# A change to a kernel

A Trainium2 kernel in raw Bass. Each change is traced through the code before it is run; then its result is given, and at the end why.

## The inputs

From the reference program:

~~~python
D_MODEL = 2048
BATCH = 1
SEQ = 256
DEPTH = 2
DEC_BATCH = 8
DEC_SEQ = 4
PAST_LEN = 2048
PAGE_SIZE = 128
ATTN_WIDTH = D_MODEL // 2
HG_WIDTH = D_MODEL // 4
CONV_WIDTH = D_MODEL // 4
MIX_WIDTH = ATTN_WIDTH + HG_WIDTH + CONV_WIDTH
HEAD_DIM = 64
N_Q_HEADS = ATTN_WIDTH // HEAD_DIM
N_KV_HEADS = N_Q_HEADS // 4
Q_PER_KV = N_Q_HEADS // N_KV_HEADS
KV_WIDTH = N_KV_HEADS * HEAD_DIM
WINDOW = 128
ROPE_THETA = 500000.0
ROT_DIM = HEAD_DIM // 4
ATTN_SCALE = HEAD_DIM ** -0.5
NEG_BIG = -1e30
HG_DV = 128
HG_HEADS = HG_WIDTH // HG_DV
HG_DK = 128
HG_KEY = HG_HEADS * HG_DK
HG_CHUNK = 64
LB_TINY = 1e-30
CONV_K = 3
D_FF = -(-8 * D_MODEL // (3 * 256)) * 256
NORM_EPS = 1e-6
IN_SIZES = (ATTN_WIDTH, KV_WIDTH, KV_WIDTH,
            HG_KEY, HG_KEY, HG_WIDTH, HG_WIDTH,
            CONV_WIDTH, CONV_WIDTH, CONV_WIDTH)
IN_WIDTH = sum(IN_SIZES)
kernel_name = "hymba_swa_hgrn2_shortconv_decode_step"
_drawn_inputs = setup_inputs
def setup_inputs(seed: int = 0) -> dict:
    key = jax.random.key(seed)
    ks = jax.random.split(key, 17)
    f32 = jnp.float32
    win_buf = min(WINDOW, PAST_LEN)
    nrm = lambda k, shape, s: jax.random.normal(k, shape, f32) * s
    return {
        "x_prompt": nrm(ks[0], (BATCH, SEQ, D_MODEL), 1.0),
        "x_sample": nrm(ks[1], (DEC_BATCH, DEC_SEQ, D_MODEL), 1.0),
        "cache_attn_k": nrm(ks[2], (DEPTH, DEC_BATCH, win_buf, N_KV_HEADS, HEAD_DIM), 1.0),
        "cache_attn_v": nrm(ks[3], (DEPTH, DEC_BATCH, win_buf, N_KV_HEADS, HEAD_DIM), 1.0),
        "state_hgrn": nrm(ks[4], (DEPTH, DEC_BATCH, HG_HEADS, HG_DK, HG_DV), 0.5),
        "state_conv": nrm(ks[5], (DEPTH, DEC_BATCH, CONV_K - 1, CONV_WIDTH), 1.0),
        "w_in": nrm(ks[6], (DEPTH, D_MODEL, IN_WIDTH), D_MODEL ** -0.5),
        "attn_sink": nrm(ks[7], (DEPTH, N_Q_HEADS), 1.0),
        "hgrn_lower_bounds": nrm(ks[8], (DEPTH, HG_KEY), 0.1),
        "hgrn_norm": 1.0 + nrm(ks[9], (DEPTH, HG_HEADS, HG_DV), 0.02),
        "conv_w": nrm(ks[10], (DEPTH, CONV_K, CONV_WIDTH), CONV_K ** -0.5),
        "w_out": nrm(ks[11], (DEPTH, MIX_WIDTH, D_MODEL), MIX_WIDTH ** -0.5),
        "norm_mix": 1.0 + nrm(ks[12], (DEPTH, D_MODEL), 0.02),
        "norm_ffn": 1.0 + nrm(ks[13], (DEPTH, D_MODEL), 0.02),
        "w_gate_up": nrm(ks[14], (DEPTH, D_MODEL, 2 * D_FF), D_MODEL ** -0.5),
        "w_down": nrm(ks[15], (DEPTH, D_FF, D_MODEL), D_FF ** -0.5),
        "norm_final": 1.0 + nrm(ks[16], (D_MODEL,), 0.02),
    }
def setup_inputs(seed=0):
    import zlib
    import numpy as np
    out = dict(_drawn_inputs(seed))
    spreads = {}
    factors = {'attn_sink': 2.998, 'hgrn_norm': 6.808, 'norm_ffn': 2.948, 'norm_final': 2.899}
    for name, (base, spread) in spreads.items():
        noise = np.random.default_rng([zlib.crc32(name.encode()), seed]).standard_normal(out[name].shape)
        drawn = base * np.exp(spread * noise) if base else spread * noise
        out[name] = __import__('jax').numpy.asarray(drawn.astype(out[name].dtype))
    for name, factor in factors.items():
        out[name] = (out[name] * factor).astype(out[name].dtype)
    return out
~~~

## The kernel

This version passes the check below. Parts that the changes do not touch are left out, as marked.

~~~python
from contextlib import ExitStack
import concourse.bass as bass
from concourse import mybir
ALU = mybir.AluOpType
ACT = mybir.ActivationFunctionType
AX = mybir.AxisListType
F32 = mybir.dt.float32
F32R = mybir.dt.float32r
P = 128
D_MODEL = 2048
SEQ = 256
DEPTH = 2
DEC_BATCH, DEC_SEQ = 8, 4
SAMP = DEC_BATCH * DEC_SEQ
TOK = SEQ + SAMP
WINDOW = 128
HEAD_DIM = 64
N_Q, N_KV = 16, 4
# ... lines 19 to 22 left out
ROT_DIM, ROPE_THETA = 16, 500000.0
NORM_EPS = 1e-6
LB_TINY = 1e-30
NEG_BIG = -1e30
# ... lines 27 to 29 left out
IN_TILES = 40
SLAB_K, SLAB_N = 4, 256
# ... lines 32 to 35 left out
HQ, HF, HI, HG, Q0, Q1, KV, CB, CC, CH = (4 * i for i in range(10))
# ... lines 37 to 39 left out
UP_GROUPS = [f for f in FF_PART]
DOWN_SLABS = [KC // 2 * (f // SLAB_K) for f in FF_PART]
DOWN_GROUPS = KC // 2
SLABS = IN_SLABS + 2 * OUT_SLABS + sum(UP_SLABS) + sum(DOWN_SLABS)
# ... lines 44 to 50 stand in the diff
MASKED = (1, 2, 3, 4)
C_COS, C_SIN, C_ROT, C_ID, C_MASKP, C_HM, C_MC, C_MN, C_SM, C_VM, C_LB = range(11)
C_WIDTH = (TOK, TOK, P, P, 3 * P, P, P, SAMP, SAMP, DEC_BATCH, DEPTH * DEPTH)
C_AT = [sum(C_WIDTH[:i]) for i in range(len(C_WIDTH) + 1)]
# ... lines 55 to 57 left out
class Steps:
    def __init__(self, sem, names):
        self.sem, self.names, self.n = sem, names, 0
        self.start = len(names) + 1
    def step(self, name):
        assert self.names[self.n % len(self.names)] == name, (name, self.names[self.n % len(self.names)])
        self.n += 1
        return 1
    def at(self, trip, name):
        return trip * len(self.names) + (self.names.index(name) + 1 + self.start)
    def last(self, trip, name):
        return trip * len(self.names) + (self.names.index(name) + 2)
    def before(self, trip):
        return trip * len(self.names) + self.start
def build(nc, wstream, x_in, consts, params, conv_buf, kt_cache, v_cache, caches, s_cache,
          y_out, kp_out, vp_out, ks_out, vs_out, caches_out, hp_out, hs_out, cv_out):
    ctx = ExitStack()
    with ctx:
        def sem(name):
            return ctx.enter_context(nc.semaphore(name))
# ... lines 78 to 83 left out
        def sb(name, shape, dt=F32):
            t = nc.alloc_sbuf_tensor_at(name, shape, dt, offset=place[0])
            place[0] += size(shape)
            assert place[0] <= nc.sbuf_usable_end, (name, place[0], nc.sbuf_usable_end)
            return t
# ... lines 89 to 93 left out
        def sub(where, name, shape, dt=F32):
            t = nc.alloc_sbuf_tensor_at(name, shape, dt, offset=where[0])
            where[0] += size(shape)
            assert where[0] <= where[1], name
            return t
        cst = sb("cst", [P, C_AT[-1]])
        par = sb("par", [P, P_AT[-1]])
        mean_x = sb("mean_x", [P, P])
# ... lines 102 to 108 stand in the diff
        oml = sb("oml", [P, DEPTH * HG_HEADS])
        lbc = sb("lbc", [P, DEPTH * HG_HEADS])
        lbt = sb("lbt", [P, 4, DEPTH * HG_HEADS])
        x = sb("x", [P, KC, TOK])
        xh_at = place[0]
        xh = sb("xh", [P, KC, TOK], F32R)
        xl = sb("xl", [P, KC, TOK], F32R)
        mh = sb("mh", [P, 8, TOK], F32R)
        ml = sb("ml", [P, 8, TOK], F32R)
        rstd = sb("rstd", [P, TOK])
# ... lines 119 to 126 left out
        pj = sub(mix, "pj", [P, IN_TILES, TOK])
# ... lines 128 to 152 left out
        f = sub(u, "f", [P, TOK])
        q = sub(u, "q", [P, TOK])
        osq = sub(u, "osq", [P, TOK])
# ... lines 156 to 171 stand in the diff
        krg = sub(u, "krg", [P, TOK])
        rs_a = sub(u, "rope_sin", [P, 2, TOK])
        krx = sub(u, "krx", [P, TOK])
# ... lines 175 to 177 left out
        kct = [sub(o, f"kct{i}", [P, DEC_BATCH, WINDOW]) for i, o in enumerate(over)]
        vct = [sub(o, f"vct{i}", [P, DEC_BATCH, P]) for i, o in enumerate(over)]
        kvt = sub(t, "kvt", [P, 2, P])
        vnt = sub(t, "vnt", [SAMP, P])
        qs = sub(t, "qs", [P, DEC_BATCH, 4, DEC_SEQ])
        sst = sub(t, "sst", [P, 2, P])
        ss = sub(t, "ss", [P, 2, WINDOW + SAMP])
# ... lines 185 to 192 left out
        mb = [ctx.enter_context(nc.psum_tensor(f"mb{i}", [P, 512], F32)) for i in range(4)]
        def const(i):
            return cst[:, C_AT[i]:C_AT[i + 1]]
        cos, sin, rot, ident = const(C_COS), const(C_SIN), const(C_ROT), const(C_ID)
        def strided(view, skip, *dims):
            return bass.AP(view.tensor, view.offset + skip, [view.ap[0], *dims])
        def lev_q(i):
            return qk[:, (1, 0, 2)[i % 3], 0, :]
        def lev_k(i):
            return qk[:, (1, 0, 2)[i % 3], 1, :]
        TOT_AT = [None, 0, 144, 216, 248, 264, 272, 276]
        def lev_t(i):
            return f[:, 0:TOK] if i == 0 else tot[:, TOT_AT[i]:TOT_AT[i] + (TOK if i < 3 else SEQ) // (1 << i)]
# ... lines 206 to 210 left out
        ones_set = sem("ones_set")
# ... lines 212 to 227 left out
        gw_steps = sem("gate_product_steps")
        fh_ready = sem("ffn_hi_ready")
        fl_ready = sem("ffn_lo_ready")
# ... lines 231 to 238 stand in the diff
        ht = Steps(sem("hgrn_tensor"), ["base", "L1", "vt", "L2", "L3", "L4", "L5", "L6", "L7", "kt", "X", "hp", "ss", "out",
                                        "norm"])
        masks_made = sem("half_masks_made")
        h_load = sem("hgrn_state_loaded")
        h_store = sem("hgrn_state_stored")
        cvv = Steps(sem("conv_vector"), ["pad", "u", "us", "w0", "w1", "w2", "cm", "cms", "ml"])
        cva = Steps(sem("conv_scalar"), ["buf", "hi"])
        cvp = Steps(sem("conv_gpsimd"), ["new", "stored"])
        c_load = sem("conv_buffer_loaded")
        c_store = sem("conv_buffer_stored")
        av = Steps(sem("attn_vector"), [s for n in ROPE_ORDER for s in (f"sin{n}", f"rot{n}")]
# ... lines 250 to 254 left out
        aa = Steps(sem("attn_scalar"), ["krx", "qs", "es0", "kvt", "pT0", "es1", "ah0", "pT1", "es2", "ah1", "pT2", "es3", "ah2",
                                        "pT3", "ah3", "sst", "ses", "pts", "sah"])
        ap_ = Steps(sem("attn_gpsimd"), [f"cos{n}" for n in ROPE_ORDER] + ["vst", "stored"])
        at = Steps(sem("attn_tensor"), [f"R{n}" for n in ROPE_ORDER]
# ... lines 259 to 297 left out
        def _(a):
# ... lines 299 to 304 left out
            def hi(n4, s):
# ... lines 306 to 308 left out
                a.activation(whi[slot][:], raw[slot][:], ACT.Copy).then_inc(hi_ready, 1)
# ... lines 310 to 319 left out
            def sigmoids(T, h, used):
                for name, dst, src, sgn in (("sig_f", sig_f, HF, 1.0), ("sig_nf", sig_nf, HF, -1.0),
# ... lines 322 to 324 left out
                    a.activation(dst[:], pj[:, bass.ds(src + h, 1), :].rearrange("p o t -> p (o t)"), ACT.Sigmoid,
                                 scale=sgn).then_inc(hs.sem, hs.step(name))
            def hgrn(T, h, l, last):
                for _ in range(4):
                    yield
# ... lines 330 to 336 stand in the diff
                    def used(name):
                        if name == "sig_g":
                            a.wait_ge(hp.sem, hp.at(T, "gate"))
# ... lines 340 to 346 left out
                a.wait_ge(hv.sem, hv.at(T, "e4"))
                a.wait_ge(ht.sem, ht.at(T, "L7"))
                a.activation(AT[0:32, 0:3:2, 32:64], two(mb[2][0:32, 0:256])[:, :, 32:64], ACT.Copy)
                a.activation(AT[64:96, 0:3:2, 96:128], two(mb[2][64:96, 0:256])[:, :, 96:128], ACT.Copy)
                a.activation(AT[0:64, 0:3:2, 64:128], two(mb[2][0:64, 256:512])[:, :, 64:128], ACT.Copy)
# ... lines 352 to 363 stand in the diff
                a.wait_ge(ht.sem, ht.at(T, "out"))
                a.activation(osq[:], mb[0][:, 0:TOK], ACT.Square).then_inc(ha.sem, ha.step("osq"))
                a.activation(osb[:], mb[0][:, 0:TOK], ACT.Copy).then_inc(ha.sem, ha.step("osb"))
                a.activation(one_col[:, 0:1], eps[:], ACT.Sqrt)
                yield
                a.wait_ge(ht.sem, ht.at(T, "norm"))
                a.activation(osq[:], mb[3][:, 0:TOK], ACT.Sqrt, bias=eps[:]).then_inc(ha.sem, ha.step("root"))
                yield
                a.wait_ge(hv.sem, hv.at(T, "o2"))
                apart(a)
                a.activation(mh[:, bass.ds(h, 1), :].rearrange("p o t -> p (o t)"), osb[:], ACT.Copy
                             ).then_inc(ha.sem, ha.step("mh"))
                a.wait_ge(ha.sem, ha.at(T, "hp"))
                a.dma_start(hp_out[bass.ds(T, 1)].rearrange("o d e -> d (o e)"), s2[:]).then_inc(h_store, 16)
                a.wait_ge(hv.sem, hv.at(T, "ssb"))
                a.dma_start(hs_out[bass.ds(T, 1)].rearrange("o d b e -> d (o b) e"), s0[:]).then_inc(h_store, 16)
                yield
            def conv(T):
# ... lines 382 to 392 left out
                a.activation(ah[:, 0:4, :], pj[:, CB:CB + 4, :], ACT.Copy).then_inc(cva.sem, cva.step("hi"))
                yield
            def attn(T, gg, l):
# ... lines 396 to 399 left out
                def exps(u):
                    a.wait_ge(av.sem, av.at(T, f"ds{u}"))
# ... lines 402 to 413 left out
                def out_hi(u):
                    a.wait_ge(at.sem, at.at(T, f"pv{u}"))
                    a.activation(out[:, 4 + u, 0:SEQ], mb[2][:, 0:SEQ], ACT.Copy).then_inc(aa.sem, aa.step(f"ah{u}"))
# ... lines 417 to 419 left out
                a.activation(krx[64:128, :], krg[0:64, :], ACT.Copy).then_inc(aa.sem, aa.step("krx"))
                yield
                a.wait_ge(av.sem, av.at(T, "rot3"))
                for g in range(2):
                    for i in range(4):
                        half = 64 * (i % 2)
# ... lines 426 to 432 left out
                a.activation(vnt[:], mb[3][0:SAMP, 0:P], ACT.Copy).then_inc(aa.sem, aa.step("kvt"))
# ... lines 434 to 447 left out
                a.activation(sst[:, 1, :], mb[1][:, 0:P], ACT.Copy).then_inc(aa.sem, aa.step("sst"))
# ... lines 449 to 461 left out
                a.activation(out[:, 4:8, SEQ:TOK], asb[:], ACT.Copy).then_inc(aa.sem, aa.step("sah"))
# ... lines 463 to 469 left out
            def ffn_part(l, n4, g, part):
                def pair(i):
# ... lines 472 to 479 left out
                    apart(a)
                    a.activation(fh[:, bass.ds(2 * i, 2), :], fa[:], ACT.Copy).then_inc(fh_ready, 1)
                if part == 0:
# ... lines 483 to 489 stand in the diff
            a.activation(lbt[:, 2, :], lbt[:, 1, :], ACT.Exp).then_inc(lb_exp, 1)
            for j in range(KC // 2):
                if j % 2 == 0:
                    hi(0, j // 2)
                a.wait_ge(x_loaded[j // 2], 16)
                for c in range(2 * j, 2 * j + 2):
                    m = a.activation(xh[:, c, :], x[:, c, :], ACT.Copy, scale=par[:, P_AT[P_GAIN] + c:P_AT[P_GAIN] + c + 1])
# ... lines 497 to 561 left out
        def _(v):
# ... lines 563 to 591 left out
            def out_proj(bank, tile):
                for c in range(2):
                    m = v.tensor_tensor(pj[:, bass.ds(tile + c, 1), :].rearrange("p o t -> p (o t)"),
                                        gp[2 * bank + c][:, 0:TOK], rstd[:], ALU.mult)
                m.then_inc(group_out, 1)
            def out_add(bank, j):
                for c in range(2):
                    xc = x[:, bass.ds(2 * j + c, 1), :].rearrange("p o t -> p (o t)")
                    m = v.tensor_tensor(xc, gp[2 * bank + c][:, 0:TOK], xc, ALU.add)
                m.then_inc(group_out, 1)
            def half_masks(l):
                for i in MASKED:
                    b = ident.rearrange("p (b j) -> p b j", j=2 * HALVES[i])[:, :, 0:HALVES[i]]
# ... lines 605 to 617 stand in the diff
                v.tensor_scalar(lev_k(1)[:, 1:TOK:2], sig_nf[:, 1:TOK:2], oml[:, bass.ds(T, 1)], None, ALU.mult
                                ).then_inc(ho.sem, ho.step("k"))
                v.wait_ge(hs.sem, hs.at(T, "sig_q"))
                v.scalar_tensor_tensor(q[:], pj[:, bass.ds(HQ + h, 1), :].rearrange("p o t -> p (o t)"), HG_SCALE,
                                       sig_q[:], ALU.mult, ALU.mult).then_inc(ho.sem, ho.step("q"))
                v.wait_ge(hs.sem, hs.at(T, "sig_f"))
                v.tensor_scalar(f[:], sig_f[:], oml[:, bass.ds(T, 1)], lbc[:, bass.ds(T, 1)], ALU.mult, ALU.add
# ... lines 625 to 627 left out
                v.tensor_tensor(lev_q(1), q[:], f[:], ALU.mult).then_inc(ho.sem, ho.step("qf"))
                v.wait_ge(ho.sem, ho.at(T, "qf"))
                first = lev_q(1)
                v.tensor_tensor(strided(first, 1, (TOK - 1, 2), (2, TOK // 2)),
                                strided(first, 1, (3 * TOK - 1, 2), (2, TOK // 2)),
                                strided(f[:], 0, (1, 2), (2, TOK // 2)), ALU.mult).then_inc(ho.sem, ho.step("l1"))
            def level(T, i):
                v.wait_ge(hv.sem, hv.at(T, f"l{i}")) if i > 1 else v.wait_ge(ho.sem, ho.at(T, "l1"))
                h = 1 << i
                n = (TOK if i == 1 else SEQ) // (2 * h)
                old, new, t_ = lev_q(i), lev_q(i + 1), lev_t(i)
                v.tensor_tensor(lev_t(i + 1), t_[:, 0:2 * ((TOK if i == 1 else SEQ) // (2 * h)):2],
                                t_[:, 1:2 * ((TOK if i == 1 else SEQ) // (2 * h)):2], ALU.mult)
                v.tensor_tensor(strided(new, h, (TOK - h, 2), (2 * h, n), (1, h)),
                                strided(old, h, (TOK - h, 2), (2 * h, n), (1, h)),
                                strided(t_, 0, (1, 2), (2, n), (0, h)), ALU.mult)
                v.tensor_copy(strided(new, 0, (TOK + h, 2), (2 * h, n), (1, h)),
                              strided(old, 0, (TOK + h, 2), (2 * h, n), (1, h))).then_inc(hv.sem, hv.step(f"l{i + 1}"))
            def whole(T):
                v.wait_ge(hv.sem, hv.at(T, "l7"))
                v.tensor_scalar(lev_k(8)[:, 0:P], lev_k(7)[:, 0:P], lev_t(7)[:, 1:2], None, ALU.mult)
                v.tensor_copy(lev_k(8)[:, P:SEQ], lev_k(7)[:, P:SEQ]).then_inc(hv.sem, hv.step("l8"))
            def near(T, i, bank):
                h = HALVES[i]
                n = P // (2 * h)
                v.wait_ge(ht.sem, ht.at(T, f"L{i}"))
                apart(v)
                v.copy_predicated(AT[:, 0:3:2, :].rearrange("p m (b j) -> p m b j", b=n)[:, :, :, h:2 * h],
                                  half_mask[i][:].bitcast(mybir.dt.uint32).unsqueeze(1).unsqueeze(3)
                                  .to_broadcast([P, 2, n, h]),
                                  mb[bank][:, 0:256].rearrange("p (m b j) -> p m b j", m=2, b=n)[:, :, :, h:2 * h]
                                  ).then_inc(hv.sem, hv.step(f"e{i}"))
            def hgrn(T, h, l, last):
                v.wait_ge(hv.sem, hv.before(T))
# ... lines 662 to 668 stand in the diff
                yield
                v.wait_ge(ht.sem, ht.at(T, "base"))
                level(T, 2)
                yield
                yield
                v.tensor_tensor(strided(AT[:, 0, :], 0, (2 * P, 2), (2, P // 2), (1, 2)),
                                strided(mb[0][:], 0, (P, 2), (2, P // 2), (2 * P + 1, 2)),
                                strided(const(C_HM), 0, (0, 2), (2, P // 2), (1, 2)), ALU.mult
# ... lines 677 to 725 stand in the diff
                v.wait_ge(hv.sem, hv.at(T, "ri"))
                v.scalar_tensor_tensor(osb[:], osb[:], pcol(P_HN, T), osq[:], ALU.mult, ALU.mult
                                       ).then_inc(hv.sem, hv.step("o1"))
                v.wait_ge(hv.sem, hv.at(T, "o1"))
# ... lines 730 to 736 stand in the diff
                                mh[:, bass.ds(h, 1), :].rearrange("p o t -> p (o t)").bitcast(F32), ALU.subtract
                                ).then_inc(hv.sem, hv.step("ml"))
                yield
            def conv(T):
# ... lines 741 to 744 left out
                v.wait_ge(ap_.sem, ap_.at(T * 2 + 1, "vst"))
# ... lines 746 to 780 left out
                v.tensor_tensor(al[:, 0:4, :], pj[:, CB:CB + 4, :], ah[:, 0:4, :].bitcast(F32), ALU.subtract
                                ).then_inc(cvv.sem, cvv.step("ml"))
                yield
            def attn(T, gg, l):
# ... lines 785 to 802 left out
                def scores(u):
# ... lines 804 to 811 left out
                    v.tensor_reduce(s_[:, 0, 2:4], w[:, :, P:3 * P], AX.X, ALU.max).then_inc(av.sem, av.step(f"mx{u}"))
# ... lines 813 to 816 left out
                    v.tensor_tensor(both(5), both(0), sink, ALU.max).then_inc(av.sem, av.step(f"mm{u}"))
                    v.wait_ge(av.sem, av.at(T, f"mm{u}"))
                    v.tensor_scalar(s_[:, 1, :], s_[:, 5, :], -1.0, None, ALU.mult).then_inc(av.sem, av.step(f"nm{u}"))
                    v.wait_ge(av.sem, av.at(T, f"nm{u}"))
                    v.tensor_tensor(both(2), both(1), sink, ALU.add).then_inc(av.sem, av.step(f"ds{u}"))
                def probs(u):
                    s_, w = st[u % 2], sc[u % 2]
                    v.wait_ge(aa.sem, aa.at(T, f"es{u}"))
                    v.tensor_tensor(s_[:, 0, :], s_[:, 3, :], s_[:, 4, :], ALU.add).then_inc(av.sem, av.step(f"den{u}"))
# ... lines 826 to 862 left out
                v.wait_ge(at.sem, at.at(T, "ss"))
# ... lines 864 to 870 left out
                v.tensor_reduce(sts[:, 0, :], ss[:], AX.X, ALU.max).then_inc(av.sem, av.step("smx"))
# ... lines 872 to 877 left out
                v.tensor_tensor(sts[:, 2, :], sts[:, 1, :], sink, ALU.add).then_inc(av.sem, av.step("sds"))
                yield
                v.wait_ge(aa.sem, aa.at(T, "ses"))
                v.tensor_tensor(sts[:, 0, :], sts[:, 3, :], sts[:, 4, :], ALU.add).then_inc(av.sem, av.step("sden"))
# ... lines 882 to 889 left out
                for g in range(2):
                    for half in range(2):
                        rows = mb[1][64 * g:64 * g + 64, 0:P].rearrange("p (b i t) -> p i b t", b=DEC_BATCH, i=4)
# ... lines 893 to 962 left out
            for l in range(DEPTH):
# ... lines 964 to 979 left out
                    lower_bounds()
                else:
                    in_groups(0)
# ... lines 983 to 989 stand in the diff
                def head(h, last):
                    fill = hgrn(l * HG_HEADS + h, h, l, last)
                    next(fill)
# ... lines 993 to 1049 left out
                if c % 4 == 3:
                    m.then_inc(y_ready, 1)
        @block.gpsimd
        def _(e):
# ... lines 1054 to 1060 stand in the diff
            PER = 1 + KC
            def squares_start(tn):
                e.memset(acc2[:], 0.0).then_inc(sq_new, 1)
            def squares(tn, j):
                xs = x[:, bass.ds(2 * j, 2), :] if not isinstance(j, int) else x[:, 2 * j:2 * j + 2, :]
                apart(e)
                e.tensor_tensor(sq2[:], xs, xs, ALU.mult).then_inc(sq_new, 1)
                e.wait_ge(sq_new, tn * PER + 2 * j + 2)
                e.tensor_tensor(acc2[:], acc2[:], sq2[:], ALU.add).then_inc(sq_new, 1)
                e.wait_ge(sq_new, tn * PER + 2 * j + 3)
            def hgrn(T, h, l):
                e.wait_ge(group_out, hgrn_in(l))
# ... lines 1073 to 1080 stand in the diff
                rows = bass.ds(T * CACHE_PART, CACHE_PART)
                e.dma_start(caches_out[rows], caches[rows, DEC_SEQ:, :]).then_inc(cache_moved, 16)
                e.dma_start(s0[:], s_cache[bass.ds(T, 1)].rearrange("o d b e -> d (o b) e")).then_inc(h_load, 16)
                e.wait_ge(hs.sem, hs.at(T, "sig_g"))
                apart(e)
                e.tensor_tensor(gate[:], pj[:, bass.ds(HG + h, 1), :].rearrange("p o t -> p (o t)"), sig_g[:], ALU.mult
                                ).then_inc(hp.sem, hp.step("gate"))
                e.wait_ge(ha.sem, ha.at(T, "vt"))
# ... lines 1089 to 1096 stand in the diff
                apart(e)
                e.dma_start(cbuf[:], conv_buf[bass.ds(T, 1)].rearrange("o p c j -> p (o c) j")).then_inc(c_load, 16)
                e.wait_ge(cvv.sem, cvv.at(T, "us"))
# ... lines 1100 to 1106 left out
                e.dma_start(cv_out[bass.ds(T, 1)].rearrange("o p c j -> p (o c) j"), cnew[:]).then_inc(c_store, 16)
                e.wait_ge(c_store, T * 16 + 16)
                e.sem_inc(cvp.sem, cvp.step("stored"))
            def attn(T, gg, l):
# ... lines 1111 to 1124 left out
                e.tensor_copy(vst_a[:], pj[:, bass.ds(gg + (KV + 2), 1), :].rearrange("p o t -> p (o t)")
                              ).then_inc(ap_.sem, ap_.step("vst"))
# ... lines 1127 to 1131 left out
                e.dma_start(kct[gg][:], kt_cache[bass.ds(T, 1)].rearrange("o p b s -> p (o b) s")).then_inc(a_load[0], 16)
                e.dma_start(vct[gg][:], v_cache[bass.ds(T, 1)].rearrange("o s b d -> s (o b) d")).then_inc(a_load[1], 16)
                for src, prompt, sample in ((krg, kp_out, ks_out), (vst_a, vp_out, vs_out)):
                    e.wait_ge(ap_.sem, ap_.at(T, "vst"))
# ... lines 1136 to 1150 left out
            for j in range(KC // 2):
# ... lines 1152 to 1154 left out
                e.tensor_tensor(acc2[:], acc2[:], (sq2, gs)[j % 2][:], ALU.add).then_inc(sq_added, 1)
# ... lines 1156 to 1200 left out
        def _(t):
# ... lines 1202 to 1204 left out
            def group(n4, s0, m, g, bank, mov, fill=None, halves=True):
                t.wait_ge(group_out, g + 1)
                for s in range(m):
                    slot = (s0 + s) % RING
                    mov(s)
                    t.wait_ge(lo_ready, n4 * RING + (s0 + s + 1 + RING))
                    for c in range(2):
                        out = gp[2 * bank + c][:, 0:TOK]
                        for k in range(SLAB_K):
# ... lines 1214 to 1216 left out
                            first, last = s == 0 and k == 0, s == m - 1 and k == SLAB_K - 1
                            t.matmul(out, w_hi, mv_hi, start=first, stop=False)
                            t.matmul(out, w_hi, mv_lo, start=False, stop=False)
                            mm = t.matmul(out, w_lo, mv_hi, start=False, stop=last)
                        if c == 1:
                            mm.then_inc(slab_used, 1)
# ... lines 1223 to 1238 left out
            def from_ffn(base):
                def mov(s, k=None):
                    if k is None:
                        t.wait_ge(fl_ready, base + 2 * (s + 1))
# ... lines 1243 to 1249 left out
            def hgrn(T, h, l):
                yield
                def pairs(i, bank, at_):
                    for m_ in range(2):
                        cols = slice(m_ * P, (m_ + 1) * P)
                        mm = t.matmul(mb[bank][:, at_ + m_ * P:at_ + (m_ + 1) * P], lev_k(i)[:, cols], lev_q(i)[:, cols],
                                      start=True, stop=True)
                    return mm
                t.wait_ge(ho.sem, ho.at(T, "l1"))
                t.wait_ge(ha.sem, ha.last(T, "osb"))
                for r in range(2):
                    for m_ in range(2):
                        cols = slice(m_ * P, (m_ + 1) * P)
# ... lines 1263 to 1273 stand in the diff
                t.wait_ge(hp.sem, hp.at(T, "vst"))
# ... lines 1275 to 1281 stand in the diff
                yield
                t.wait_ge(hv.sem, hv.at(T, "l3"))
                t.wait_ge(hv.sem, hv.at(T, "base"))
                pairs(3, 0, 0).then_inc(ht.sem, ht.step("L3"))
# ... lines 1286 to 1292 stand in the diff
                t.wait_ge(ha.sem, ha.at(T, "vt"))
                pairs(5, 2, 0).then_inc(ht.sem, ht.step("L5"))
                yield
                yield
                t.wait_ge(hv.sem, hv.at(T, "l6"))
                pairs(6, 2, 256).then_inc(ht.sem, ht.step("L6"))
                t.wait_ge(hv.sem, hv.at(T, "l7"))
                t.wait_ge(hv.sem, hv.at(T, "e2"))
                t.matmul(mb[3][:, 384:512], lev_k(7)[:, 0:P], lev_q(7)[:, P:SEQ], start=True, stop=True
                         ).then_inc(ht.sem, ht.step("L7"))
                yield
# ... lines 1304 to 1316 stand in the diff
                t.matmul(mb[3][:, 0:P], vk[:, 2, :], vk[:, 0, :], start=True, stop=False)
                t.matmul(mb[3][:, 0:P], vk[:, 3, :], vk[:, 1, :], start=False, stop=True).then_inc(ht.sem, ht.step("hp"))
# ... lines 1319 to 1339 stand in the diff
                t.wait_ge(group_out, attn_in(l))
                if gg == 0:
                    t.wait_ge(hv.sem, hv.last(l * HG_HEADS + HG_HEADS, "ssb"))
                    t.wait_ge(ha.sem, ha.last(l * HG_HEADS + HG_HEADS, "root"))
                t.wait_ge(av.sem, av.before(T))
                t.wait_ge(aa.sem, aa.before(T))
                def partners(n):
                    tile = 4 * gg + Q0 + n if n < 4 else gg + KV
                    t.matmul(mb[ROPE_ORDER.index(n) % 4][:, 0:TOK], rot, pj[:, bass.ds(tile, 1), :].rearrange("p o t -> p (o t)"),
                             start=True, stop=True).then_inc(at.sem, at.step(f"R{n}"))
                def score(u):
# ... lines 1351 to 1353 left out
                    for m_ in range(2):
                        for i in range(2):
                            rows = slice(64 * i, 64 * i + 64)
                            keys = krg if i == u // 2 else krx
                            mm = t.matmul(mb[i][:, m_ * P:(2 * m_ + 1) * P], qg[rows, u, m_ * P:(m_ + 1) * P],
                                          keys[rows, 0:(m_ + 1) * P], start=True, stop=True)
                    mm.then_inc(at.sem, at.step(f"sc{u}"))
                def turn(u):
# ... lines 1362 to 1366 left out
                    for i in range(2):
                        for c in range(3):
                            mm = t.transpose(mb[2 + i][:, c * P:(c + 1) * P], sc[u % 2][:, i, c * P:(c + 1) * P], ident)
                    mm.then_inc(at.sem, at.step(f"pt{u}"))
                def values(u):
                    t.wait_ge(aa.sem, aa.at(T, f"pT{u}"))
                    for m_ in range(2):
                        for i in range(2):
                            kv, rows = slice(64 * (u // 2), 64 * (u // 2) + 64), slice(64 * i, 64 * i + 64)
                            mm = t.matmul(mb[2][rows, m_ * P:SEQ], kvt[:, m_, kv], pT[u % 2][:, i, 2 * m_ * P:(2 + m_) * P],
                                          start=(m_ == 0), stop=(m_ == 1))
                    mm.then_inc(at.sem, at.step(f"pv{u}"))
# ... lines 1379 to 1386 left out
                t.wait_ge(ap_.sem, ap_.at(T, "vst"))
                for m_ in range(2):
                    t.transpose(mb[2][:, m_ * P:(m_ + 1) * P], vst_a[:, m_ * P:(m_ + 1) * P], ident)
                t.transpose(mb[3][0:SAMP, 0:P], vst_a[:, SEQ:TOK], ident).then_inc(at.sem, at.step("tv"))
# ... lines 1391 to 1403 left out
                for b in range(DEC_BATCH):
                    for g in range(2):
                        rows = slice(64 * g, 64 * g + 64)
                        t.matmul(mb[g][:, 16 * b:16 * b + 16], kct[gg][rows, b, :],
                                 qs[rows, b, :, :].rearrange("p i t -> p (i t)"), start=True, stop=True)
                for g in range(2):
                    rows = slice(64 * g, 64 * g + 64)
                    mm = t.matmul(mb[g][:, P:P + SAMP],
                                  qs[rows, :, :, :].rearrange("p b i t -> p (b i t)"), krg[rows, SEQ:TOK],
                                  start=True, stop=True)
                mm.then_inc(at.sem, at.step("st"))
                yield
                t.wait_ge(aa.sem, aa.at(T, "sst"))
                for g in range(2):
                    mm = t.transpose(mb[0][:, 256 + g * P:256 + (g + 1) * P], sst[:, g, :], ident)
                mm.then_inc(at.sem, at.step("ss"))
# ... lines 1420 to 1422 left out
                for g in range(2):
                    t.transpose(mb[2][:, g * P:(g + 1) * P], ss[:, g, 0:WINDOW], ident)
                    mm = t.transpose(mb[2][0:SAMP, 256 + g * P:256 + (g + 1) * P], ss[:, g, WINDOW:], ident)
                mm.then_inc(at.sem, at.step("pts"))
# ... lines 1427 to 1429 left out
                for g in range(2):
                    rows = slice(64 * g, 64 * g + 64)
                    t.matmul(mb[1][rows, 0:P], vnt[:, rows], ptn[:, g, :], start=True, stop=False)
                for b in range(DEC_BATCH):
                    for g in range(2):
                        rows = slice(64 * g, 64 * g + 64)
                        mm = t.matmul(mb[1][rows, 16 * b:16 * b + 16], vct[gg][:, b, rows],
# ... lines 1437 to 1443 stand in the diff
                xin = from_x(l * 2)
                if l == 0:
                    def late():
# ... lines 1447 to 1517 left out
def constants():
    import numpy as np
    c = np.zeros((P, C_AT[-1]), np.float32)
    def at(i):
        return c[:, C_AT[i]:C_AT[i + 1]]
    half = ROT_DIM // 2
# ... lines 1524 to 1536 left out
    own = np.where(i[None, :] <= i[:, None], 0.0, NEG_BIG)
# ... lines 1538 to 1548 left out
def weight_stream(w_in, w_out, w_gate_up, w_down):
# ... lines 1550 to 1555 left out
    for l in range(DEPTH):
        at = l * SLABS
# ... lines 1558 to 1565 left out
        rows = w_out[l].reshape(4, D_MODEL // 4, D_MODEL)
# ... lines 1567 to 1577 left out
def kernel(**inputs):
# ... lines 1579 to 1587 left out
    rows = np.broadcast_to(sink.reshape(DEPTH, 1, N_KV, 4, 1), (DEPTH, DEC_BATCH, N_KV, 4, DEC_SEQ))
# ... lines 1589 to 1633 left out
~~~

## The check

Each version is built for the chip and then run in the instruction-level simulator with its race detector on. The run must end, and the outputs must be finite and agree with the reference within bounds. A version can fail by a data race, a semaphore race, a deadlock, NaN or inf, wrong values, a read of memory that it has not written, or a refusal by the build. The simulator fills memory that was never written with NaN and refuses most reads of bytes that still belong to an earlier tile.

## Change 1, to the kernel above

~~~diff
--- before.py
+++ after.py
@@ -44,7 +44,8 @@
 GROUPS = IN_GROUPS + 2 * OUT_GROUPS + sum(UP_GROUPS) + 2 * DOWN_GROUPS
 FF_PAIRS = FF_TILES // 2
 SUB = 2
-TWICE = 96
+COPIES = P // SAMP
+NEW_STATE = ((0, 0), (1, 0), (2, 0), (3, P))
 CACHE_PART = 2 * DEPTH * DEC_BATCH // (DEPTH * HG_HEADS)
 ROPE_ORDER = (4, 0, 1, 2, 3)
 HALVES = [1 << i for i in range(7)]
@@ -102,7 +103,7 @@
         mean_h = sb("mean_h", [P, P])
         eps = sb("eps", [P, 1])
         sel = sb("sel", [P, SAMP])
-        own = sb("own", [TWICE, 4])
+        own = sb("own", [P, DEC_BATCH // COPIES])
         qz = sb("qz", [P, DEC_BATCH, SAMP])
         half_mask = {i: sb(f"half_mask{i}", [P, P // (2 * HALVES[i])]) for i in MASKED}
         one_col = sb("one_col", [P, 2])
@@ -156,16 +157,15 @@
         qk = sub(t, "qk", [P, 3, 2, TOK])
         tot = sub(t, "tot", [P, TOK])
         AT = sub(t, "AT", [P, 3, P])
-        ATs = sub(t, "ATs", [SAMP, SAMP])
-        vst = sub(t, "vst", [P, SEQ + TWICE])
+        vst = sub(t, "vst", [P, SEQ + P])
         vk = sub(t, "vk", [P, 4, P])
-        vks = sub(t, "vks", [TWICE, 2, P])
+        vks = sub(t, "vks", [P, 2, P])
         t[0] = max(t[0], temp[0] + 14496)
         s2 = sub(t, "s2", [P, P])
         s0 = sub(t, "s0", [P, DEC_BATCH, P])
-        vm = sub(t, "vm", [TWICE, 4, P])
+        vm = sub(t, "vm", [P, DEC_BATCH // COPIES, P])
         xs = sub(t, "xs", [P, P])
-        ks3 = sub(t, "ks3", [P, 3, SAMP])
+        ks4 = sub(t, "ks4", [P, COPIES, SAMP])
         osb = sub(t, "osb", [P, TOK])
         t, u = list(temp), list(tail)
         qg = sub(u, "qg", [P, 4, TOK])
@@ -231,8 +231,8 @@
         y_ready = sem("y_ready")
         y_stored = sem("y_stored")
         ho = Steps(sem("hgrn_opening"), ["k", "q", "f", "qf", "l1"])
-        hv = Steps(sem("hgrn_vector"), ["l2", "qz", "l3", "base", "e1", "bs", "e1s", "l4", "e2", "l5", "e3", "l6", "l7", "l8",
-                                        "e4", "ssa", "ri", "o1", "o2", "ssb", "ml"])
+        hv = Steps(sem("hgrn_vector"), ["l2", "qz", "l3", "base", "e1", "l4", "e2", "l5", "e3", "l6", "l7", "l8",
+                                        "e4", "bs", "e1s", "ssa", "ssb", "ri", "o1", "o2", "ml"])
         hs = Steps(sem("hgrn_sigmoids"), ["sig_f", "sig_nf", "sig_q", "sig_g"])
         ha = Steps(sem("hgrn_scalar"), ["vt", "far", "kt", "X", "hp", "osq", "osb", "root", "mh"])
         hp = Steps(sem("hgrn_gpsimd"), ["vst", "gate", "vm"])
@@ -330,7 +330,8 @@
                 a.wait_ge(ht.sem, ht.last(T, "norm"))
                 a.wait_ge(ht.sem, ht.at(T, "vt"))
                 a.activation(vk[:, 0:2, :], mb[2][:, 0:256].rearrange("p (m e) -> p m e", m=2), ACT.Copy)
-                a.activation(vks[:, 0, :], mb[2][0:TWICE, 256:384], ACT.Copy).then_inc(ha.sem, ha.step("vt"))
+                a.activation(xs[P - SAMP:P, :], mb[2][P - SAMP:P, 256:384], ACT.Copy)
+                a.activation(vks[:, 0, :], mb[2][:, 256:384], ACT.Copy).then_inc(ha.sem, ha.step("vt"))
                 for _ in range(2):
                     yield
                 if not last:
@@ -352,12 +353,12 @@
                 a.wait_ge(ht.sem, ht.at(T, "kt"))
                 a.activation(AT[:, 1, :], mb[3][:, 384:512], ACT.Copy).then_inc(ha.sem, ha.step("far"))
                 a.activation(vk[:, 2:4, :], two(mb[3][:, 0:256]), ACT.Copy)
-                a.activation(vks[:, 1, :], mb[3][0:TWICE, 256:384], ACT.Copy).then_inc(ha.sem, ha.step("kt"))
+                a.activation(vks[:, 1, :], mb[3][:, 256:384], ACT.Copy).then_inc(ha.sem, ha.step("kt"))
                 a.wait_ge(ht.sem, ht.at(T, "X"))
-                a.activation(xs[:], mb[0][:, 384:512], ACT.Copy).then_inc(ha.sem, ha.step("X"))
+                a.activation(xs[0:P - SAMP, :], mb[0][0:P - SAMP, 384:512], ACT.Copy).then_inc(ha.sem, ha.step("X"))
                 yield
                 a.wait_ge(h_store, T * 32 + 32)
-                a.wait_ge(ht.sem, ht.at(T, "hp"))
+                a.wait_ge(ht.sem, ht.at(T, "ss"))
                 apart(a)
                 a.activation(s2[:], mb[3][:, 0:P], ACT.Copy).then_inc(ha.sem, ha.step("hp"))
                 yield
@@ -483,7 +484,7 @@
                     pair(0)
                 with a.Fori(1 - part, FF_PART[part] // 2) as i:
                     pair(i)
-            a.wait_ge(ones_set, 5)
+            a.wait_ge(ones_set, 4)
             a.activation(one_col[:, 1:2], eps[:], ACT.Copy)
             a.wait_ge(par_loaded, 16)
             a.wait_ge(lb_steps, 2 * DEPTH)
@@ -605,13 +606,13 @@
                     m = v.tensor_reduce(half_mask[i][:], b, AX.X, ALU.add)
                 if l == 0:
                     v.tensor_reduce(sel[:], ident.rearrange("p (g t) -> p t g", t=SAMP), AX.X, ALU.add)
-                    for i in range(2):
-                        m = v.tensor_copy(own[64 * i:64 * i + SAMP, :], const(C_VM)[0:SAMP, 4 * i:4 * i + 4])
+                    for i in range(COPIES):
+                        m = v.tensor_copy(own[SAMP * i:SAMP * (i + 1), :], const(C_VM)[0:SAMP, 2 * i:2 * i + 2])
                 m.then_inc(masks_made, 1)
                 v.wait_ge(masks_made, l + 1)
                 apart(v)
             def opening(T, h):
-                v.wait_ge(ht.sem, ht.last(T, "L7"))
+                v.wait_ge(ht.sem, ht.last(T, "X"))
                 v.wait_ge(hv.sem, hv.last(T, "l8"))
                 v.wait_ge(hs.sem, hs.at(T, "sig_nf"))
                 v.tensor_scalar(lev_k(0), sig_nf[:], oml[:, bass.ds(T, 1)], None, ALU.mult)
@@ -662,7 +663,7 @@
                 v.wait_ge(ht.sem, ht.last(T, "out"))
                 level(T, 1)
                 v.wait_ge(hv.sem, hv.at(T, "l2"))
-                v.tensor_copy(ks3[:], lev_k(2)[:, SEQ:TOK].unsqueeze(1).to_broadcast([P, 3, SAMP]))
+                v.tensor_copy(ks4[:], lev_k(2)[:, SEQ:TOK].unsqueeze(1).to_broadcast([P, COPIES, SAMP]))
                 v.tensor_copy(strided(qz[:], 0, (SAMP + DEC_SEQ, DEC_BATCH), (1, DEC_SEQ)),
                               lev_q(2)[:, SEQ:TOK].rearrange("p (b j) -> p b j", j=DEC_SEQ)
                               ).then_inc(hv.sem, hv.step("qz"))
@@ -677,49 +678,57 @@
                                 ).then_inc(hv.sem, hv.step("base"))
                 v.wait_ge(hv.sem, hv.at(T, "base"))
                 near(T, 1, 1)
-                v.tensor_tensor(ATs[:].rearrange("p (i r) -> p i r", r=2),
-                                strided(mb[1][0:SAMP, :], 256 + SAMP, (2, SAMP // 2), (SAMP + 1, 2)),
-                                const(C_HM)[0:SAMP, 0:SAMP].rearrange("p (i r) -> p i r", r=2), ALU.mult
+                level(T, 3)
+                yield
+                yield
+                v.wait_ge(hv.sem, hv.at(T, "e1"))
+                near(T, 2, 3)
+                level(T, 4)
+                yield
+                yield
+                v.wait_ge(hv.sem, hv.at(T, "e2"))
+                near(T, 3, 0)
+                level(T, 5)
+                yield
+                v.wait_ge(ht.sem, ht.at(T, "L4"))
+                level(T, 6)
+                yield
+                v.wait_ge(ht.sem, ht.at(T, "L5"))
+                whole(T)
+                v.wait_ge(hv.sem, hv.at(T, "e3"))
+                near(T, 4, 1)
+                yield
+                yield
+                own_rows = slice(P - SAMP, P)
+                v.wait_ge(ht.sem, ht.at(T, "X"))
+                v.tensor_tensor(sel[own_rows, :].rearrange("p (i r) -> p i r", r=2),
+                                strided(mb[1][own_rows, :], 256 + SAMP, (2, SAMP // 2), (SAMP + 1, 2)),
+                                const(C_HM)[own_rows, own_rows].rearrange("p (i r) -> p i r", r=2), ALU.mult
                                 ).then_inc(hv.sem, hv.step("bs"))
                 v.wait_ge(hv.sem, hv.at(T, "bs"))
                 apart(v)
                 apart(v)
-                v.copy_predicated(ATs[:].rearrange("p (b j) -> p b j", j=4)[:, :, 2:4],
-                                  half_mask[1][0:SAMP, 0:DEC_BATCH].bitcast(mybir.dt.uint32).unsqueeze(2)
+                v.copy_predicated(sel[own_rows, :].rearrange("p (b j) -> p b j", j=4)[:, :, 2:4],
+                                  half_mask[1][own_rows, P // 4 - DEC_BATCH:].bitcast(mybir.dt.uint32).unsqueeze(2)
                                   .to_broadcast([SAMP, DEC_BATCH, 2]),
-                                  mb[1][0:SAMP, 256:256 + SAMP].rearrange("p (b j) -> p b j", j=4)[:, :, 2:4]
+                                  mb[1][own_rows, 256:256 + SAMP].rearrange("p (b j) -> p b j", j=4)[:, :, 2:4]
                                   ).then_inc(hv.sem, hv.step("e1s"))
-                level(T, 3)
-                yield
-                yield
-                v.wait_ge(hv.sem, hv.at(T, "e1"))
-                near(T, 2, 3)
-                level(T, 4)
-                yield
-                yield
-                v.wait_ge(hv.sem, hv.at(T, "e2"))
-                near(T, 3, 0)
-                level(T, 5)
-                yield
-                v.wait_ge(ht.sem, ht.at(T, "L4"))
-                level(T, 6)
-                yield
-                v.wait_ge(ht.sem, ht.at(T, "L5"))
-                whole(T)
-                v.wait_ge(hv.sem, hv.at(T, "e3"))
-                near(T, 4, 1)
-                yield
-                yield
                 if not last:
                     opening(T + 1, h + 1)
                 yield
-                def sample_state(half, name, bank):
-                    v.wait_ge(ht.sem, ht.at(T, "out"))
-                    for b in range(4 * half, 4 * half + 4):
-                        m = v.scalar_tensor_tensor(s0[:, b, :], s0[:, b, :], lev_t(2)[:, SEQ // 4 + b:SEQ // 4 + b + 1],
-                                                   mb[bank][:, (b % 4) * P:(b % 4 + 1) * P], ALU.mult, ALU.add)
+                def new_state(name, groups):
+                    v.wait_ge(ht.sem, ht.at(T, "ss"))
+                    for i in groups:
+                        bank, at_ = NEW_STATE[i]
+                        for j in range(2):
+                            b = 2 * i + j
+                            m = v.scalar_tensor_tensor(s0[:, b, :], s0[:, b, :],
+                                                       lev_t(2)[:, SEQ // 4 + b:SEQ // 4 + b + 1],
+                                                       mb[bank][:, at_ + j * P:at_ + (j + 1) * P], ALU.mult, ALU.add)
                     m.then_inc(hv.sem, hv.step(name))
-                sample_state(0, "ssa", 1)
+                new_state("ssa", (0,))
+                v.wait_ge(ha.sem, ha.at(T, "hp"))
+                new_state("ssb", (1, 2, 3))
                 yield
                 v.wait_ge(ha.sem, ha.at(T, "root"))
                 v.reciprocal(osq[:], osq[:]).then_inc(hv.sem, hv.step("ri"))
@@ -730,7 +739,6 @@
                 v.wait_ge(hp.sem, hp.at(T, "gate"))
                 v.tensor_tensor(osb[:], osb[:], gate[:], ALU.mult).then_inc(hv.sem, hv.step("o2"))
                 yield
-                sample_state(1, "ssb", 2)
                 yield
                 v.wait_ge(ha.sem, ha.at(T, "mh"))
                 v.tensor_tensor(ml[:, bass.ds(h, 1), :].rearrange("p o t -> p (o t)"), osb[:],
@@ -983,7 +991,7 @@
                 with v.Fori(1, 4) as i:
                     in_groups(i)
                 v.wait_ge(const_loaded, 16)
-                v.wait_ge(ones_set, 5)
+                v.wait_ge(ones_set, 4)
                 half_masks(l)
                 v.wait_ge(group_out, hgrn_in(l))
                 opening(l * HG_HEADS, 0)
@@ -1054,7 +1062,6 @@
             e.memset(mean_x[:], 1.0 / D_MODEL).then_inc(ones_set, 1)
             e.memset(mean_h[:], 1.0 / HG_D).then_inc(ones_set, 1)
             e.memset(eps[:], NORM_EPS).then_inc(ones_set, 1)
-            e.memset(own[:], 0.0).then_inc(ones_set, 1)
             e.memset(qz[:], 0.0).then_inc(ones_set, 1)
             for s in (hp, cvp, ap_):
                 e.sem_inc(s.sem, s.start)
@@ -1073,8 +1080,8 @@
                 e.wait_ge(ht.sem, ht.last(T, "vt"))
                 apart(e)
                 e.tensor_copy(vst[:, 0:TOK], pj[:, bass.ds(HI + h, 1), :].rearrange("p o t -> p (o t)"))
-                e.tensor_copy(vst[:, TOK:].rearrange("p (i t) -> p i t", i=2),
-                              pj[:, bass.ds(HI + h, 1), SEQ:TOK].to_broadcast([P, 2, SAMP])
+                e.tensor_copy(vst[:, TOK:].rearrange("p (i t) -> p i t", i=COPIES - 1),
+                              pj[:, bass.ds(HI + h, 1), SEQ:TOK].to_broadcast([P, COPIES - 1, SAMP])
                               ).then_inc(hp.sem, hp.step("vst"))
                 e.wait_ge(h_store, T * 32 + 32)
                 apart(e)
@@ -1089,8 +1096,8 @@
                 apart(e)
                 e.wait_ge(ht.sem, ht.last(T, "ss"))
                 apart(e)
-                e.tensor_tensor(vm[:], vks[:, 0:1, :].to_broadcast([TWICE, 4, P]),
-                                own[:].unsqueeze(2).to_broadcast([TWICE, 4, P]), ALU.mult).then_inc(hp.sem, hp.step("vm"))
+                e.tensor_tensor(vm[:], vks[:, 0:1, :].to_broadcast([P, DEC_BATCH // COPIES, P]),
+                                own[:].unsqueeze(2).to_broadcast([P, DEC_BATCH // COPIES, P]), ALU.mult).then_inc(hp.sem, hp.step("vm"))
             def conv(T):
                 e.wait_ge(at.sem, at.at(T * 2 + 1, "R3"))
                 e.wait_ge(ap_.sem, ap_.at(T * 2 + 1, "vst"))
@@ -1263,11 +1270,7 @@
                         mm = t.matmul(mb[0][:, (2 * r + m_) * P:(2 * r + m_ + 1) * P], lev_k(r)[:, cols], q[:, cols],
                                       start=True, stop=True)
                 mm.then_inc(ht.sem, ht.step("base"))
-                t.wait_ge(hv.sem, hv.last(T, "ssa"))
-                for r in range(2):
-                    t.matmul(mb[1][0:SAMP, 256 + (r + 1) * SAMP:256 + (r + 2) * SAMP], lev_k(r)[:, SEQ:TOK], q[:, SEQ:TOK],
-                             start=True, stop=True)
-                t.matmul(mb[1][0:SAMP, 256:256 + SAMP], lev_k(1)[:, SEQ:TOK], lev_q(1)[:, SEQ:TOK], start=True, stop=True)
+                t.wait_ge(hv.sem, hv.last(T, "ssb"))
                 pairs(1, 1, 0).then_inc(ht.sem, ht.step("L1"))
                 yield
                 yield
@@ -1275,7 +1278,7 @@
                 t.wait_ge(hv.sem, hv.last(T, "ssb"))
                 for m_ in range(2):
                     t.transpose(mb[2][:, m_ * P:(m_ + 1) * P], vst[:, m_ * P:(m_ + 1) * P], ident)
-                t.transpose(mb[2][0:TWICE, 256:384], vst[:, SEQ:SEQ + TWICE], ident).then_inc(ht.sem, ht.step("vt"))
+                t.transpose(mb[2][:, 256:384], vst[:, SEQ:SEQ + P], ident).then_inc(ht.sem, ht.step("vt"))
                 t.wait_ge(hv.sem, hv.at(T, "l2"))
                 t.wait_ge(ha.sem, ha.last(T, "root"))
                 pairs(2, 3, 0).then_inc(ht.sem, ht.step("L2"))
@@ -1286,7 +1289,7 @@
                 yield
                 yield
                 t.wait_ge(hv.sem, hv.at(T, "l4"))
-                t.wait_ge(hv.sem, hv.at(T, "e1s"))
+                t.wait_ge(hv.sem, hv.at(T, "e1"))
                 pairs(4, 1, 0).then_inc(ht.sem, ht.step("L4"))
                 yield
                 t.wait_ge(hv.sem, hv.at(T, "l5"))
@@ -1304,13 +1307,20 @@
                 t.wait_ge(hv.sem, hv.at(T, "l8"))
                 for m_ in range(2):
                     t.transpose(mb[3][:, m_ * P:(m_ + 1) * P], lev_k(8)[:, m_ * P:(m_ + 1) * P], ident)
-                t.transpose(mb[3][0:TWICE, 256:384], ks3[:].rearrange("p i t -> p (i t)"), ident
+                t.transpose(mb[3][:, 256:384], ks4[:].rearrange("p i t -> p (i t)"), ident
                             ).then_inc(ht.sem, ht.step("kt"))
                 t.wait_ge(hv.sem, hv.at(T, "e3"))
                 t.wait_ge(h_load, T * 16 + 16)
-                for b in range(DEC_BATCH):
-                    rows = slice(32 * (b % 4), 32 * (b % 4) + 32)
-                    mm = t.matmul(mb[0][rows, 384:512], qz[:, b, :], s0[:, b, :], start=(b < 4), stop=(b >= 4))
+                t.wait_ge(hv.sem, hv.at(T, "e4"))
+                own_rows = slice(P - SAMP, P)
+                for i in range(3):
+                    for b in range(3 * i, min(3 * i + 3, DEC_BATCH)):
+                        rows = slice(SAMP * (b % 3), SAMP * (b % 3 + 1))
+                        mm = t.matmul(mb[0][rows, 384:512], qz[:, b, :], s0[:, b, :], start=(b < 3), stop=(b + 3 >= DEC_BATCH))
+                    left, right = ((0, q), (1, q), (1, lev_q(1)))[i]
+                    at_ = 256 + ((1, 2, 0)[i]) * SAMP
+                    mm = t.matmul(mb[1][own_rows, at_:at_ + SAMP], lev_k(left)[:, SEQ:TOK], right[:, SEQ:TOK],
+                                  start=True, stop=True)
                 mm.then_inc(ht.sem, ht.step("X"))
                 yield
                 t.wait_ge(ha.sem, ha.at(T, "kt"))
@@ -1319,21 +1329,22 @@
                 t.wait_ge(hp.sem, hp.at(T, "vm"))
                 t.wait_ge(hv.sem, hv.at(T, "e4"))
                 t.wait_ge(ha.sem, ha.at(T, "far"))
-                for i in range(2):
-                    rows = slice(64 * i, 64 * i + SAMP)
-                    mm = t.matmul(mb[1 + i][:], vks[rows, 1, :], vm[rows].rearrange("p b e -> p (b e)"),
+                t.wait_ge(ha.sem, ha.at(T, "X"))
+                t.wait_ge(hv.sem, hv.at(T, "e1s"))
+                for i, (bank, at_) in enumerate(NEW_STATE):
+                    rows = slice(SAMP * i, SAMP * (i + 1))
+                    mm = t.matmul(mb[bank][:, at_:at_ + 2 * P], vks[rows, 1, :], vm[rows].rearrange("p b e -> p (b e)"),
                                   start=True, stop=True)
                 mm.then_inc(ht.sem, ht.step("ss"))
                 yield
-                t.wait_ge(ha.sem, ha.at(T, "X"))
+                t.wait_ge(hv.sem, hv.at(T, "ssa"))
                 t.matmul(mb[0][:, 0:2 * P], vk[:, 0, :], AT[:, 0:2, :].rearrange("p m t -> p (m t)"), start=True, stop=False)
                 t.matmul(mb[0][:, P:2 * P], vk[:, 1, :], AT[:, 2, :], start=False, stop=True)
-                t.matmul(mb[0][:, SEQ:TOK], vks[0:SAMP, 0, :], ATs[:], start=True, stop=False)
-                mm = t.matmul(mb[0][:, SEQ:TOK], xs[:], sel[:], start=False, stop=True)
+                mm = t.matmul(mb[0][:, SEQ:TOK], xs[:], sel[:], start=True, stop=True)
                 mm.then_inc(ht.sem, ht.step("out"))
                 yield
                 t.wait_ge(ha.sem, ha.at(T, "osq"))
-                t.wait_ge(ha.sem, ha.at(T, "hp"))
+                t.wait_ge(hv.sem, hv.at(T, "ssb"))
                 t.matmul(mb[3][:, 0:TOK], mean_h[:], osq[:], start=True, stop=True).then_inc(ht.sem, ht.step("norm"))
                 yield
             def attn(T, gg, l):
@@ -1437,7 +1448,7 @@
                                       pts[:, g, 16 * b:16 * b + 16], start=False, stop=(b == DEC_BATCH - 1))
                 mm.then_inc(at.sem, at.step("pvs"))
                 yield
-            t.wait_ge(ones_set, 5)
+            t.wait_ge(ones_set, 4)
             for l in range(DEPTH):
                 n4 = l * (SLABS // RING)
                 g = l * GROUPS
~~~

### Trace

1. Hunks in order.
- Constants: `TWICE` becomes `COPIES` = 4, and `NEW_STATE` gives four (bank, column) pairs. `own` is [128,2].
- SBUF: `ATs` removed, `vst` +32 columns, `vks` 128 rows, `vm` [128,2,128], `ks4` [128,4,32].
- `hv`: "bs", "e1s" and "ssb" move.
- Scalar: `xs` rows 96-127 filled at "vt" and rows 0-95 at "X"; "hp" waits on "ss".
- `ones_set` 5 to 4 in three waits, and the `own` memset goes.
- Vector: `own` filled from four slices; `opening` waits on last "X"; bs/e1s write `sel` after "X"; `new_state` replaces `sample_state`.
- GpSimd: three extra copies in `vst`, and the new `vm`.
- Tensor: sample pairs move from L1 to X; the state matmul becomes four; out uses one `xs`/`sel` matmul; waits move.

2. Space. Before the `max`, `ATs` gives back 128 B and `vst` takes 128 B. After it, `vm` shrinks by 1024 B and `ks4` grows by 128 B. `own` does not grow. Nothing grows overall.

3. `ones_set`. The memsets left are `mean_x`, `mean_h`, `eps` and `qz`, which makes 4. `own` gets rows 32i to 32i+31 for i = 0..3, columns 2i and 2i+1 of the eight in `C_VM`, so all 128 rows are written. Does GpSimd read it too early? It waits on `ha` "vt", which follows tensor "vt", after "base", after `ho` "l1", after `half_masks` waited on `masks_made`. Ordered.

4. `hv` order in code: l2, qz, l3, base, e1, l4, e2, l5, e3, l6, l7, l8, e4, bs, e1s, ssa, ssb, ri, o1, o2, ml. This equals the list, so the assert in `step` holds. `last(T)` equals `at(T-1)`, 21 steps per trip on both sides.

5. Are `lev_k(0)`, `lev_k(1)`, `lev_q(1)` and `q` still intact at X, after the higher levels? Levels 0, 3 and 6 share slot 1; levels 1, 4 and 7 share slot 0. `level` uses n = SEQ//(2h) for i > 1: at i = 2, n = 32 blocks of 8, columns 0-255 only. `whole` also stops at SEQ. Columns 256-287 therefore keep levels 0 and 1. The next overwrite is `opening(T+1)`, which waits on `ht.last(T+1,"X")` = X of T. `q` is covered by the same wait.

6. Columns of the sample products: i = 0 puts k0·q at 288, i = 1 puts k1·q at 320, i = 2 puts k1·q1 at 256. The read at 256+32 with steps 2 and 33 takes even columns from 288 and odd ones from 320, as before. Rows 96-127 of `half_mask[1]` belong to 4-wide blocks 24-31, and `P // 4 - DEC_BATCH` is 24. `C_HM` is applied over all 128 prompt rows in 2-wide blocks, so its last diagonal block has the same role as its first. Its definition is left out.

7. X accumulation. Quadrant 0 takes b = 0,3,6; quadrant 1 takes 1,4,7; quadrant 2 takes 2,5. Start for b < 3; stop at 5,6,7. The Trainium skill's PSUM page makes `first_mm` clear bits per bank and 32-partition quadrant, so the three open groups are independent. The interleaved products go to `mb[1]`, each whole with its own start. Rows 96-127 of `mb[0]` at 384 are not written by X, and the copy reads `mb[0][0:P - SAMP, 384:512]` only.

8. `xs` and `sel`. `xs` rows 96-127 come from `mb[2]` rows 96-127 at 256, the fourth copy of v: `vst[:, TOK:]` is 96 wide, three copies after the original. That write follows the wait for `ht.last(T, "norm")`, after the previous out has read `xs`. `sel` rows 0-95 stay three stacked identities; rows 96-127 are rewritten each trip after X(T), which follows out(T-1) on the tensor queue, where matmuls complete in order. Out(T) sees the new rows because ss waited on "e1s" and `ha` "X". The single product sums the old two terms; values agree.

9. The state. `vks[rows,1]` and `vm[rows]` start at partitions 0,32,64,96 with K = 32, and group i carries batches 2i and 2i+1 through `own`. Could row tiles meet in one bank? The skill's PSUM page says different row tiles must not write one bank together; banks 0,1,2,3 are distinct. Columns 128-383 of `mb[3]` hold transposes already copied ("kt"), and hp at 0-127 is a closed group whose data a start does not clear.

10. Bank collisions.
- X writes `mb[1]` after "e4" and `mb[0]` after "e3".
- ss writes bank 0 after `ha` "X", bank 1 after "e1s", bank 2 after "far", which follows the scalar reads of L5 and L6, and bank 3 after "kt".
- Scalar reads hp in bank 3 after "ss" while vector ssa reads bank 0; ssb waits on `ha` "hp" before bank 3.
- Out writes bank 0 after "ssa", during ssb on banks 1-3.
- Norm writes bank 3 after "ssb"; next L1 and vt wait on last "ssb".
- L4 waits on "e1", the last reader of `mb[1]` then.

11. Removed waits. Norm no longer names `ha` "hp", but "ssb" follows it. Out no longer names `ha` "X", but ss does, earlier in the queue. L1's "ssa" became the later "ssb". `s0` is updated only after "ss", which follows the X reads; its store waits on "ssb".

12. Deadlock along the engines: e4, X, (scalar X and vector e1s), ss, (ssa; hp then ssb), out, osq, norm, root, ri. No cycle appears. `opening(T+1)` needs X, which needs nothing from `opening(T+1)`.

13. Could generator segments cross group evacuation? Tensor ss (12th segment) now needs vector e1s (12th), and out (13th) needs ssa (13th); formerly the named vector waits pointed at earlier segments. Vector's 12th needs only tensor's 11th, and its 13th needs tensor's 12th. Whether an evacuation falls between is decided by driver lines left out, so this stays open; no printed line shows a cycle.

14. Weighing. Values, legality, space and PSUM order all close. The riskiest new access is the four-bank state product beside the scalar and vector reads, closed by the waits on `ha` "X", "e1s", "far" and "kt", by the scalar and vector waits on "ss", and by the ssb wait on `ha` "hp". The remaining doubt is the segment placement in step 13. The forecast is a pass.

Verdict before the run: it passes the check (chance of passing: 70 in 100).

### Result

The version passed the check. It also gave the right result on a Trainium2 chip.

## Why change 1 passed

A near version failed with a data race:

~~~text
PsumBankConflict: PSUM bank conflict (core 0): Activation READ(mb3) and the earlier PE WRITE(mb3) both use PSUM bank 7, partitions 0-31, and nothing orders them: the earlier instruction is PE instruction #954 and engine Activation is only synchronized with PE instructions through #950.
Prior Instruction I-7652 :  PE Matmult out=[dt.float32@mb3_set+128:[[512, 128], [1, 256]]] in=[dt.float32@vm_115_set+24576:[[256, 32], [1, 256]], dt.float32@vks_112_set+24704:[[256, 32], [1, 128]]] start_tensor_calc=True stop_tensor_calc=True tile_size=(32, 128) tile_position=(96, 0)  update:S[hgrn_tensor]++1
[cut]
~~~

From that version to this one:

~~~diff
--- before.py
+++ after.py
@@ -359,5 +359,5 @@
                 yield
                 a.wait_ge(h_store, T * 32 + 32)
-                a.wait_ge(ht.sem, ht.at(T, "hp"))
+                a.wait_ge(ht.sem, ht.at(T, "ss"))
                 apart(a)
                 a.activation(s2[:], mb[3][:, 0:P], ACT.Copy).then_inc(ha.sem, ha.step("hp"))
@@ -727,6 +727,7 @@
                                                        mb[bank][:, at_ + j * P:at_ + (j + 1) * P], ALU.mult, ALU.add)
                     m.then_inc(hv.sem, hv.step(name))
-                new_state("ssa", (0, 3))
-                new_state("ssb", (1, 2))
+                new_state("ssa", (0,))
+                v.wait_ge(ha.sem, ha.at(T, "hp"))
+                new_state("ssb", (1, 2, 3))
                 yield
                 v.wait_ge(ha.sem, ha.at(T, "root"))
@@ -1344,5 +1345,5 @@
                 yield
                 t.wait_ge(ha.sem, ha.at(T, "osq"))
-                t.wait_ge(ha.sem, ha.at(T, "hp"))
+                t.wait_ge(hv.sem, hv.at(T, "ssb"))
                 t.matmul(mb[3][:, 0:TOK], mean_h[:], osq[:], start=True, stop=True).then_inc(ht.sem, ht.step("norm"))
                 yield
~~~

The place most easily broken is PSUM bank `mb[3]` around "hp" and "ss". `NEW_STATE` sends state group 3 to `mb[3]`, columns 128 to 383, soon after "hp" writes columns 0 to 127. Scalar's copy of `mb[3][:, 0:P]` reads that bank. The rule, from the Trainium skill's PSUM page and enforced in the message, is that two engines may not use one bank and quadrant unordered, even at disjoint columns.

In the near version that copy's only wait on Tensor was `ht.at(T, "hp")`. Its message names PE instruction #954, the state matmul at `tile_position=(96, 0)` writing `mb3_set+128`, while Activation was synchronized through #950, likely the last "hp" matmul. The passing line `a.wait_ge(ht.sem, ht.at(T, "ss"))` closes this pair.

The other two differences guard the same bank. Near, `new_state("ssa", (0, 3))` let Vector read `mb[3]` beside Scalar's "hp" read; now `v.wait_ge(ha.sem, ha.at(T, "hp"))` precedes `new_state("ssb", (1, 2, 3))`. As group 3 moved to "ssb", norm, which rewrites `mb[3]`, waits on `hv.at(T, "ssb")`, which already follows "hp". No message names either of these pairs; their failure alone was not run.

The trace in hindsight. The forecast was right. Step 10 decided it, naming "Scalar reads hp in bank 3 after "ss"" and the ssb wait on `ha` "hp"; step 11 closed the norm wait. Recounted and right: 21 `hv` steps, 4 memsets, blocks 24-31, stops at 5, 6, 7, and the 12th and 13th segments. One wording is false, step 13: "Vector's 12th needs only tensor's 11th"; when not last, its `opening(T + 1, h + 1)` also waits on the sigmoid steps "sig_nf", "sig_q" and "sig_f" of trip T + 1. Steps 6 and 13 rested on left-out lines, the `C_HM` definition and the drivers; the pass settles both for this run.

To carry over. When a change places a new matmul output in a PSUM bank that another engine still reads, check, for that bank and quadrant, that the reader waits for the last matmul ahead of it or that the new matmul waits for the reader, and that later readers and writers of the bank wait in turn, even where the columns are disjoint.
